# A change to a kernel

A Trainium2 kernel in raw Bass. Each change is traced through the code before it is run; then its result is given, and at the end why.

## The inputs

From the reference program:

~~~python
D_MODEL = 1024
BATCH = 1
SEQ = 256
DEPTH = 2
DEC_BATCH = 8
DEC_SEQ = 8
PAST_LEN = 2048
PAGE_SIZE = 128
N_MEM = 256
D_A = 512
K_A = 31
D_B = 1024
K_B = 4
H_B = 8
BW_B = D_B // H_B
LRU_C = 8.0
D_C = 512
H_C = 4
DH_C = D_C // H_C
N_BRANCH = 3
D_IN = 2 * D_A + 2 * D_B + D_C + N_BRANCH * D_MODEL
SPLITS = (2 * D_A, 2 * D_A + D_B, 2 * D_A + 2 * D_B, 2 * D_A + 2 * D_B + D_C)
D_FF = 2816
N_EXPERTS = 8
TOP_K = 2
D_FF_E = 2816
N_DENSE = (DEPTH + 1) // 2
N_MOE = DEPTH // 2
ALPHA = (2.0 * DEPTH) ** 0.25
BETA = (8.0 * DEPTH) ** -0.25
LN_EPS = 1e-5
kernel_name = 'hybrid_conv_rglru_memxattn_decoder_step'
~~~

The reference program's inputs, by name, type and shape:

~~~text
x_prompt: float32 [1, 256, 1024]
x_sample: float32 [8, 8, 1024]
state_conv_a: float32 [2, 8, 30, 512]
state_conv_b: float32 [2, 8, 3, 1024]
state_rglru: float32 [2, 8, 1024]
cache_mem_k: float32 [2, 8, 256, 4, 128]
cache_mem_v: float32 [2, 8, 256, 4, 128]
mem_prompt: float32 [1, 256, 1024]
w_in: float32 [2, 1024, 6656]
b_in: float32 [2, 6656]
w_conv_a: float32 [2, 31, 512]
b_conv_a: float32 [2, 512]
ln_a_g: float32 [2, 512]
ln_a_b: float32 [2, 512]
w_a_out: float32 [2, 512, 1024]
w_conv_b: float32 [2, 4, 1024]
b_conv_b: float32 [2, 1024]
w_rg_a: float32 [2, 8, 128, 128]
b_rg_a: float32 [2, 1024]
w_rg_x: float32 [2, 8, 128, 128]
b_rg_x: float32 [2, 1024]
lru_lambda: float32 [2, 1024]
w_b_out: float32 [2, 1024, 1024]
w_mem_kv: float32 [2, 1024, 1024]
w_c_out: float32 [2, 512, 1024]
w_mix_out: float32 [2, 1024, 1024]
ln1_g: float32 [2, 1024]
ln1_b: float32 [2, 1024]
w_ff_gate: float32 [1, 1024, 2816]
w_ff_up: float32 [1, 1024, 2816]
w_ff_down: float32 [1, 2816, 1024]
w_router: float32 [1, 1024, 8]
b_router: float32 [1, 8]
w_e_gate: float32 [1, 8, 1024, 2816]
w_e_up: float32 [1, 8, 1024, 2816]
w_e_down: float32 [1, 8, 2816, 1024]
ln2_g: float32 [2, 1024]
ln2_b: float32 [2, 1024]
~~~

## The kernel

This version passes the check below. Parts that the changes do not touch are left out, as marked.

~~~python
from contextlib import ExitStack
import concourse.bass as bass
from concourse import mybir
F32 = mybir.dt.float32
F32R = mybir.dt.float32r
I32 = mybir.dt.int32
U32 = mybir.dt.uint32
ALU = mybir.AluOpType
ACT = mybir.ActivationFunctionType
AX = mybir.AxisListType
P = 128
DEPTH = 2
D = 1024
KT = D // P
SEQ, DEC, DSEQ = 256, 8, 8
NSAMP = DEC * DSEQ
T = SEQ + NSAMP
TOK = [0, 128, T - 128]
DUP = 64
# ... lines 20 to 25 left out
D_FF = 2816
FT = D_FF // P
NE = 8
CAP = T // 2
CAP_B = CAP - P
NO_ROW = 4096
ALPHA = (2.0 * DEPTH) ** 0.25
EPS = 1e-5
QSCALE = float(P) ** -0.5
LN_STEPS = len(TOK)
HIST = 1 + JB + 2 + JA
SLOTS = 6
# ... lines 38 to 40 left out
UNIT = 1024
SBUF_FIRST, SBUF_END = 16512, 229344
BANKS = 8
TURN = (2, 0, 1)
MEAN_AFTER = 2
TAIL, HEAD = T, T + NSAMP
# ... lines 47 to 62 left out
CHUNKS = [[2 * j, 2 * j + 1] for j in range(5)] + [[FT // 2 - 1]]
NJ = len(CHUNKS)
POSITIONS = []
for _j, _pairs in enumerate(CHUNKS):
    POSITIONS += [("gate", _f) for _f in _pairs] + [("up", _f) for _f in _pairs]
# ... lines 68 to 75 stand in the diff
RING_ROW = {_s: _n for _n, _s in enumerate(dict.fromkeys(SLOT_OF))}
E_RING = 6
SPLIT_AHEAD, LOAD_AHEAD = 5, 10
BANK_G, BANK_U, BANK_T, BANK_X, BANK_D, BANK_DB = 0, 1, 2, 3, 4, 6
XT_TILES = [(BANK_G, 0, 3), (BANK_X, 3, 3), (BANK_U, 6, 2)]
def unit_at(n):
    kind, f = POSITIONS[n]
    return {"gate": 4 * f, "up": 4 * f + 2, "down": 2 * FT + 2 * f}[kind]
def before_in_slot(m):
    q = m - 1
    while SLOT_OF[q % NPOS] != SLOT_OF[m % NPOS]:
        q -= 1
# ... lines 88 to 93 stand in the diff
class Tile:
    def __init__(self, bank, use):
        self.bank, self.use, self.done = bank, use, None
class Plan:
# ... lines 98 to 114 left out
        for key in closes:
# ... lines 116 to 123 left out
    def rows(self, l, name, n_units):
# ... lines 125 to 137 left out
def make_plan():
    p = Plan()
    for l in range(DEPTH):
# ... lines 141 to 166 left out
        first = p.unit_of[l, "zb", 0]
# ... lines 168 to 216 left out
def trunk(nc, x0, x0T, chan, rows, hist, stream, router_w, router_b, experts,
# ... lines 218 to 221 left out
    with ExitStack() as ctx:
        sbuf_at = [SBUF_FIRST]
        def place(name, shape, at, dt=F32):
            return nc.alloc_sbuf_tensor_at(name, shape, dt, offset=at)
        def sb(name, shape, dt=F32):
            n = 4
            for d in shape[1:]:
                n *= d
            at = sbuf_at[0]
            sbuf_at[0] += (n + 31) // 32 * 32
            assert sbuf_at[0] <= SBUF_END, name
            return place(name, shape, at, dt)
        def sem(name):
            return ctx.enter_context(nc.semaphore(name))
        psum = ctx.enter_context(nc.psum_tensor("psum", [P, BANKS, 512], F32))
# ... lines 237 to 241 left out
        xth_at = sbuf_at[0]
        xTh = sb("xTh", [P, KT, T], F32R)
        xtl_at = sbuf_at[0]
# ... lines 245 to 248 left out
        ident = sb("ident", [P, P])
# ... lines 250 to 258 left out
        slot = sb("slot", [P, 3, 2 * NE + 1])
        share_of = sb("share_of", [P, 3, 2 * NE + 1])
        values = sb("values", [P, 3, 3])
        rows_in = sb("rows_in", [P, 2], U32)
        rows_next = sb("rows_next", [P, 2], U32)
# ... lines 264 to 270 stand in the diff
        out_acc = nc.dram_tensor("out_acc", [T, D], F32, kind="Internal").ap()
        ARENA = 28248
        arena_at = sbuf_at[0]
        arena = sb("arena", [P, ARENA])
        off = [0]
        def cut(n, a=None):
            at = off[0]
            off[0] += n
            assert off[0] <= ARENA
            v = arena[:, at:at + n]
            return v.rearrange("p (a b) -> p a b", a=a) if a else v
# ... lines 282 to 286 left out
        def share(n, *names):
            at = arena_at + 4 * off[0]
# ... lines 289 to 326 left out
        off[0] = 0
        hidden = place("hidden", [P, FT, 2 * T], arena_at, F32R)
# ... lines 329 to 332 left out
        off[0] = ARENA - 4 * JB * T - T
        xaff = cut(3 * T, 3)
        lo_rows = gg_flat[:, 0:D]
        off[0] = 0
        wph = place("wph", [P, E_RING, PAIR], arena_at, F32R)
        wpl = place("wpl", [P, E_RING, PAIR], arena_at + 4 * E_RING * PAIR, F32R)
        off[0] = 2 * E_RING * PAIR
# ... lines 340 to 348 stand in the diff
        wr = cut(KT * NE, KT)
        brow = cut(NE)
        lgT = cut(T)
        lg = cut(3 * NE, 3)
        top = cut(3 * 8, 3)
# ... lines 354 to 358 left out
        hit = cut(3 * NE, 3)
        count = cut(NE)
        nmax = cut(2)
        rows_b = lnp[:, 0, :]
        zero = place("zero", [P, 512], lnp_at + 4 * (D + 3 * CAP), F32R)
# ... lines 364 to 369 stand in the diff
        stats = sb("stats", [P, 3, 2, 6])
        mv = sb("mv", [P, 3, 4])
        lamw = sb("lamw", [P, 6, DEPTH, JB])
        topi = sb("topi", [P, 3, 8], U32)
        slot_full = [sem(f"slot_full{s}") for s in range(SLOTS)]
        e_full = [sem(f"e_full{s}") for s in range(E_RING)]
        hi_e, lo_e, mm_e = sem("hi_e"), sem("lo_e"), sem("mm_e")
        sig_done, gated_done, hid_done = sem("sig_done"), sem("gated_done"), sem("hid_done")
# ... lines 378 to 388 stand in the diff
        evac = [sem(f"evac{b}") for b in range(BANKS)]
        x_in, par_in = sem("x_in"), sem("par_in")
# ... lines 391 to 406 left out
        const_step, const_ready = sem("const_step"), sem("const_ready")
# ... lines 408 to 485 left out
        def ring_place(m):
            r = RING_ROW[SLOT_OF[m % NPOS]]
            return e_ring[:, (n_units + 2 * r) % SLOTS // 2 if r < SLOTS // 2 else r]
# ... lines 489 to 501 left out
        def used(eng, kind, f, i):
            eng.wait_ge(mm_e, i * NPOS + (AT[kind, f] + 1))
# ... lines 504 to 533 left out
        def _(sp):
            for u in range(n_units):
                if u - SLOTS in plan.split:
                    sp.wait_ge(lo_done, plan.split[u - SLOTS] + 1)
                elif u - SLOTS in mem_units:
                    sp.wait_ge(meml_ready, mem_units.index(u - SLOTS) + 1)
                elif u >= SLOTS:
                    sp.wait_ge(mm_done, plan.unit_done[u - SLOTS])
                sp.dma_start(ring[:, u % SLOTS, :], stream[plan.stands_at.get(u, u)]).then_inc(slot_full[u % SLOTS], 16)
                if u == 0:
                    for k in range(0, KT, 4):
                        sp.dma_start(cb[:, k:k + 4], x0T[:, k:k + 4]).then_inc(xt_in[k // 4], 16)
            def load(m, e, i=0):
# ... lines 547 to 582 stand in the diff
            sp.wait_ge(out_moved, nv * 32 + 48)
            for t in TURN:
                r = DUP if t == 2 else 0
                sp.dma_start(x[r:P, t, :], out_acc[TOK[t] + r:TOK[t] + P]).then_inc(acc_back[t], 16)
            for m, t in enumerate(TURN):
                r = DUP if t == 2 else 0
                sp.wait_ge(x_ready, LN_STEPS * (2 * DEPTH - 1) + m + 1)
                sp.dma_start(y[TOK[t] + r:TOK[t] + P], x[r:P, t, :]).then_inc(y_out, 16)
            sp.wait_ge(y_out, 48)
        @block.gpsimd
        def _(pool):
            pool.dma_start(par[:], chan.rearrange("l p c -> p l c")).then_inc(par_in, 16)
            pool.memset(ones[:], 1.0).then_inc(const_step, 1)
            pool.memset(ident[:], 0.0).then_inc(const_step, 1)
            pool.iota(iota[:], pattern=[[1, CAP]], base=0, channel_multiplier=0,
                      allow_small_or_imprecise_dtypes=True).then_inc(const_ready, 1)
            for t, r0 in enumerate(TOK):
                pool.iota(token[:, t:t + 1], pattern=[[1, 1]], base=r0, channel_multiplier=1,
                          allow_small_or_imprecise_dtypes=True).then_inc(const_ready, 1)
            pool.wait_ge(const_step, 2)
            pool.affine_select(out=ident[:], in_=ident[:], compare_op=ALU.not_equal, fill=1.0, base=0,
                               pattern=[[-1, P]], channel_multiplier=1).then_inc(const_ready, 1)
            pool.affine_select(out=upper[:], in_=ones[:], compare_op=ALU.is_gt, fill=0.0, base=0,
                               pattern=[[1, P]], channel_multiplier=-1).then_inc(const_ready, 1)
            for l in range(DEPTH):
                if l:
                    pool.wait_ge(xn_ready, LN_STEPS * 2 * l)
                pool.dma_start(small[:], hist[l, :, JA * DEC * (K_A - 1):]).then_inc(hist_small_in, 16)
                pool.dma_start(gg_flat[:, 0:JA * DEC * (K_A - 1)], hist[l, :, 0:JA * DEC * (K_A - 1)])\
# ... lines 612 to 623 left out
                pool.dma_start(lnp[:], rows[l, 0:2].partition_broadcast(P)).then_inc(ln_in, 16)
# ... lines 625 to 660 left out
                if l < DEPTH - 1:
                    pool.dma_start(lnp[:], rows[l, 2:4].partition_broadcast(P)).then_inc(ln_in, 16)
            for t, r in ((0, 0), (1, 0), (2, DUP)):
                pool.dma_start(x_rows[TOK[t] + r:TOK[t] + P], x[r:P, t, :]).then_inc(out_moved, 16)
            pool.wait_ge(out_moved, 48)
            pool.wait_ge(xt_done, 3)
            for t in range(3):
                pool.tensor_scalar(x[:, t, :], x[:, t, :], ALPHA, None, ALU.mult).then_inc(x_scaled, 1)
            pool.wait_ge(x_scaled, 3)
            for t, r in ((0, 0), (1, 0), (2, DUP)):
                pool.dma_start(out_acc[TOK[t] + r:TOK[t] + P], x[r:P, t, :]).then_inc(acc_in, 16)
            def fetch(i):
                pool.wait_ge(idx_done, i + 1)
                pool.sem_inc(fetch_begun, 1)
                pool.indirect_dma_start(rows_a, None, x_rows, bass.IndirectOffsetOnAxis(ap=rows_in[:, 0:1], axis=0),
                                        bounds_check=T - 1, oob_is_err=False).then_inc(rows_landed, 16)
                pool.indirect_dma_start(rows_b[0:CAP_B], None, x_rows,
                                        bass.IndirectOffsetOnAxis(ap=rows_in[0:CAP_B, 1:2], axis=0),
                                        bounds_check=T - 1, oob_is_err=False).then_inc(rows_landed, 16)
            pool.wait_ge(acc_in, 48)
            pool.wait_ge(nv_ready, 1)
            nv = pool.value_load(nvi[0:1, 0:1], min_val=NE, max_val=2 * NE)
# ... lines 683 to 698 stand in the diff
            pool.dma_start(lnp[:], rows[DEPTH - 1, 2:4].partition_broadcast(P)).then_inc(ln_in, 16)
            pool.wait_ge(h_out, 16 * DEPTH)
# ... lines 701 to 704 left out
        def _(act):
# ... lines 706 to 711 left out
            for _ in range(10):
                act.sem_inc(act_placed, 1)
            make_hi(act, queue.pop(0))
            for k in range(KT):
                act.wait_ge(xt_in[k // 4], 16)
                act.copy(xTh[:, k], cb[:, k]).then_inc(xth_ready, 1)
# ... lines 718 to 729 left out
            def turned_hi(l, name, ln, first):
                for k in range(KT):
                    if k % 2 == 0:
                        filled(act, l, name, k)
                        if k >= 3:
                            act.wait_ge(xtl_ready, first + k - 2)
                        frees(act.activation(xaff[:, k % 3], bank(l, name, k)[:, 0:T], ACT.Identity,
                                             scale=col(l, ln + "_g", k), bias=col(l, ln + "_b", k)), l, name, k)
                    emptied(act, l, name, k)
                    act.copy(xTh[:, k], xaff[:, k % 3]).then_inc(xth_ready, 1)
# ... lines 740 to 747 left out
            for l in range(DEPTH):
# ... lines 749 to 770 left out
                def exponentials(n):
# ... lines 772 to 774 left out
                    frees(act.activation(pp[:, n], bank(*key)[:, 0:N_MEM], ACT.Exp, bias=stat[:, 20 + n:21 + n],
                                         scale=QSCALE, accum_out=stat[:, 30 + n:31 + n]), *key)
# ... lines 777 to 833 left out
                for n in range(JB):
                    emptied(act, l, "rg", n)
                    act.activation(aa[:, n], rr[:, n], ACT.Exp,
                                   scale=spl[:, JB * l + n:JB * l + n + 1]).then_inc(a_ready, 1)
                for n in range(KT):
                    gates_of(0, n, "yc")
                    for m in range(2 * n, min(2 * n + 2, JB)):
                        act.wait_ge(a_ready, JB * l + m + 1)
                        act.activation(rr[:, m], rr[:, m], ACT.Tanh,
                                       scale=spl[:, JB * l + m:JB * l + m + 1]).then_inc(tanh_done, 1)
# ... lines 844 to 850 left out
                for n in range(KT):
                    gates_of(1, n, "ya")
                    act.wait_ge(hg_ready, JB * l + n + 1)
                    act.copy(hgh[:, n], gg[:, n]).then_inc(hgh_ready, 1)
                for n in range(KT):
                    split_for(tile_of(l, "yb", n).done)
                    act.wait_ge(mg_ready, KT * l + n + 1)
                    act.copy(merged[:, n, HEAD:2 * T], mg[:, n, 0:SEQ]).then_inc(mgh_ready, 1)
                    act.copy(merged[:, n, TAIL:HEAD], mg[:, n, SEQ:T]).then_inc(mgh_ready, 1)
                split_for(last_rows(l, "mix", KT))
                layer_norm_std(act, 2 * l, l, "mix", one_ahead)
                if l % 2 == 0:
                    turned_hi(l, "xt", "ln1", KT)
                    for f in range(FT):
# ... lines 865 to 868 left out
                        act.activation(dsig[:, f % 2], bank(l, "g", f)[:, 0:T], ACT.Sigmoid).then_inc(dsig_ready, 1)
# ... lines 870 to 885 left out
            frees(act.copy(lgT[0:NE], bank("router")[0:NE, 0:T]), "router")
            expert_hi(act, 1)
            act.wait_ge(top_ready, 1)
            act.activation(gate2[:, :, 1], gate2[:, :, 0], ACT.Exp).then_inc(exp_ready, 1)
# ... lines 890 to 925 stand in the diff
                for n, (kind, f) in enumerate(POSITIONS):
                    j = f // 2
                    begins, ends = f == CHUNKS[j][0], f == CHUNKS[j][-1]
                    if kind == "gate" and begins and j == NJ - 1:
# ... lines 930 to 937 stand in the diff
                    if n == AT["down", CHUNKS[NJ - 2][0]]:
                        rows_hi(i + 1, 0)
                        hidden_hi(NJ - 1)
                    if n == AT["down", CHUNKS[NJ - 2][-1]]:
                        rows_hi(i + 1, 1)
                        rows_hi(i + 1, 2)
# ... lines 944 to 951 stand in the diff
            turns(act, turn)
# ... lines 953 to 959 stand in the diff
                steps[0] += 1
                ins.then_inc(dve_step, 1)
                dve.wait_ge(dve_step, steps[0])
            def mac(out, in0, scalar, in1):
                return dve.scalar_tensor_tensor(out=out, in0=in0, scalar=scalar, in1=in1, op0=ALU.mult, op1=ALU.add)
# ... lines 965 to 990 left out
            def turned_lo(l, name, ln, first):
                def low(k):
                    dve.wait_ge(xth_ready, first + k + 1)
                    dve.tensor_tensor(xTl[:, k], xaff[:, k % 3], xTh[:, k].bitcast(F32), ALU.subtract)\
                       .then_inc(xtl_ready, 1)
                for k in range(KT):
                    filled(dve, l, name, k)
                    if k % 2:
                        if k >= 3:
                            dve.wait_ge(xtl_ready, first + k - 2)
# ... lines 1001 to 1007 left out
            def residual(n, l, name):
                for order, t in enumerate(TURN):
                    for c in range(2):
# ... lines 1011 to 1014 left out
                        at = slice(DUP if t == 2 else 0, P)
# ... lines 1016 to 1029 left out
            def hidden_lo(f):
# ... lines 1031 to 1033 left out
                dve.tensor_tensor(hidden[:, f, SEQ:T], dh[:, f % 2, SEQ:T], hidden[:, f, TAIL:HEAD].bitcast(F32),
                                  ALU.subtract).then_inc(dhl_ready, 1)
# ... lines 1036 to 1042 left out
            for k in range(KT):
                dve.wait_ge(xth_ready, k + 1)
                dve.tensor_tensor(xTl[:, k], cb[:, k], xTh[:, k].bitcast(F32), ALU.subtract).then_inc(xtl_ready, 1)
                if k == 3:
# ... lines 1047 to 1052 stand in the diff
            dve.tensor_tensor(lamw[:, 0], lam, lamw[:, 2], ALU.min).then_inc(spl_ask, 1)
            dve.wait_ge(spl_exp, 1)
            link(dve.tensor_scalar(lamw[:, 0], lamw[:, 1], 2.0, None, ALU.add))
# ... lines 1056 to 1068 left out
            for l in range(DEPTH):
# ... lines 1070 to 1086 left out
                for j in range(JA):
                    if j == 3:
                        for n, u in enumerate(mem_units[2 * l:2 * l + 2]):
                            dve.wait_ge(memh_ready, 2 * l + n + 1)
                            dve.tensor_tensor(meml[:, 4 * n:4 * n + 4].rearrange("p a b -> p (a b)"),
                                              ring[:, u % SLOTS, :],
                                              memh[:, 4 * n:4 * n + 4].rearrange("p a b -> p (a b)").bitcast(F32),
                                              ALU.subtract).then_inc(meml_ready, 1)
# ... lines 1095 to 1211 left out
                for u in range(4):
# ... lines 1213 to 1218 left out
                    if u:
                        for n in (2 * u - 2, 2 * u - 1):
                            add_gated(0, "ya", n, mg_part)
                        for q in ((0, 1), (2, ), (3, ))[u - 1]:
                            p2, at = slice(2 * q, 2 * q + 2), slice(2 * q * T, 2 * q * T + 2 * T)
# ... lines 1224 to 1289 left out
            dve.memset(gate_next[:], 0.0)
            dve.memset(ys_b, 0.0)
            dve.memset(zero[:].bitcast(F32), 0.0)
            dve.memset(rows_in[:], 0)
            dve.memset(rows_next[:], 0)
            dve.wait_ge(lg_zero, 1)
            dve.wait_ge(const_ready, 6)
            dve.wait_ge(router_in, 32)
            filled(dve, "logits")
            for t in range(3):
                ins = dve.tensor_tensor(lg[:, t, :], bank("logits")[:, NE * t:NE * t + NE], brow, ALU.add)
            frees(ins, "logits")
            emptied(dve, "logits")
# ... lines 1303 to 1309 left out
            dve.tensor_tensor(gate2[:, :, 0:1], top[:, :, 1:2], top[:, :, 0:1], ALU.subtract).then_inc(top_ready, 1)
# ... lines 1311 to 1338 left out
            dve.tensor_scalar(nvi[:], nmax[:, 1:2], float(NE), None, ALU.add).then_inc(nv_ready, 1)
# ... lines 1340 to 1346 left out
            def choose(i):
                dve.tensor_copy(values[:, :, 2:3], share_of[:, :, bass.ds(i, 1)])
                for t in range(3):
                    dve.tensor_scalar(pick[:, t, :], iota[:], slot[:, t, bass.ds(i, 1)], None,
                                      ALU.is_equal).then_inc(pick_ready, 1)
            def rows_chosen(i, chosen):
                dve.wait_ge(idx_mm, i + 1)
# ... lines 1354 to 1369 stand in the diff
            for m in range(2):
                expert_lo(dve, m)
            for n in range(3):
                rows_lo(0, n)
            rows_chosen(0, psum[:, BANK_T, 0:6])
            for m in range(2, SPLIT_AHEAD):
                expert_lo(dve, m)
            def turn(i, big):
                def gate_chunk(j):
# ... lines 1379 to 1386 stand in the diff
                def up_chunk(j):
                    w = 2 * P * len(CHUNKS[j])
                    used(dve, "up", CHUNKS[j][-1], i)
                    dve.wait_ge(gated_done, i * NJ + (j + 1))
# ... lines 1391 to 1403 stand in the diff
                           .then_inc(hid_done, 1)
# ... lines 1405 to 1414 stand in the diff
                for n, (kind, f) in enumerate(POSITIONS):
                    j = f // 2
                    begins, ends = f == CHUNKS[j][0], f == CHUNKS[j][-1]
                    if n == AT["gate", 2]:
                        dve.tensor_copy(gate_out[:], gate_next[:]).then_inc(gate_cur, 1)
                        dve.tensor_copy(rows_out[:], rows_next[:]).then_inc(scur_done, 1)
                        dve.wait_ge(gate_cur, i + 1)
                        dve.wait_ge(scur_done, i + 1)
# ... lines 1423 to 1430 left out
                    if n == 0:
                        dve.wait_ge(idx_done, i + 1)
                        choose(i + 1)
                    if kind == "gate" and begins and 0 < j < NJ - 1:
                        hidden_lo(j - 1)
                    if n == AT["down", CHUNKS[NJ - 2][0]]:
                        rows_lo(i + 1, 0)
                        hidden_lo(NJ - 1)
# ... lines 1439 to 1455 stand in the diff
            for t in TURN:
                dve.wait_ge(acc_back[t], 16)
                spread(n, x, t)
            for m, t in enumerate(TURN):
                dve.wait_ge(var_ready, 3 * n + m + 1)
                dve.scalar_tensor_tensor(out=x[:, t, :], in0=x[:, t, :], scalar=mv[:, t, 0:1], in1=lnp[:, 0, :],
                                         op0=ALU.subtract, op1=ALU.mult).then_inc(xc_ready, 1)
# ... lines 1463 to 1467 left out
        def _(pe):
            def product(out, lhs, rhs, k, n, **kw):
                return pe.matmul(out, lhs, rhs, start=(k == 0), stop=(k == n - 1), **kw)
            def step(ins):
                ins.then_inc(mm_done, 1)
            def blocks(key, hi, lo, width, kt=KT, unit=None, turned=None):
                h, low = (v.rearrange("p (k n) -> p k n", n=P) for v in (unit or parts(pe, *key)))
                take(pe, *key)
                for k in range(kt):
                    if turned is not None:
                        pe.wait_ge(xtl_ready, turned + k + 1)
# ... lines 1479 to 1483 left out
            def rows_of(l, name, nk, both, made):
                def unit(k, t):
                    h, low = parts(pe, l, name, k)
                    r0 = TOK[t]
                    for c in range(2):
                        out, cs = bank(l, name, 2 * t + c), slice(512 * c, 512 * c + 512)
# ... lines 1490 to 1494 left out
                        lo, hi = both[:, k, r0:r0 + P], both[:, k, HEAD + r0:HEAD + r0 + P]
# ... lines 1496 to 1526 left out
            for l in range(DEPTH):
# ... lines 1528 to 1534 left out
                for c in range(4):
                    h, low = parts(pe, l, "v", c)
                    for m in range(2):
                        if c == 0:
                            take(pe, l, "v", m)
                        for k in (2 * c, 2 * c + 1):
                            out, cs = bank(l, "v", m), slice(512 * (k % 2), 512 * (k % 2) + 512)
# ... lines 1542 to 1595 left out
                for br, yk in BRANCHES:
# ... lines 1597 to 1622 left out
                    hi, lo = (oTh, oTl) if br == 2 else (sah, sal)
                    for n in range(KT):
                        if n % 2 == 0:
                            h, low = parts(pe, l, yk, n // 2)
# ... lines 1627 to 1639 left out
                if l % 2 == 0:
# ... lines 1641 to 1644 left out
                    rows_of(l, "down", FT, hidden, lambda f: pe.wait_ge(dhl_ready, f + 1))
# ... lines 1646 to 1662 left out
            for s in range(3):
                ins = product(bank("pos")[:, 3 * NE:4 * NE], ones[:], hit[:, s], s, 3)
            step(ins)
            def choose(i, chosen):
                pe.wait_ge(pick_ready, i * 3 + 3)
# ... lines 1668 to 1674 stand in the diff
                pe.wait_ge(rows_landed, i * 32)
                for k in range(k0, k0 + nk):
                    c = CAP * (k - k0)
                    pe.transpose(psum[:, b, c:c + P], rows_a[:, P * k:P * k + P], ident[:])
# ... lines 1679 to 1692 left out
            def turn(i, big):
                def split_of(kind, f, n, at):
                    m = AT[kind, f]
                    pe.wait_ge(lo_e, at + (m + n))
                    s = SLOT_OF[m]
                    return [v[:, s:s + n].rearrange("p s (u c) -> p (s u) c", u=2) for v in (wph, wpl)]
                def triple(out, hi, lo, h, low, first, final):
# ... lines 1700 to 1709 stand in the diff
                    for k in range(KT):
                        ks = slice(P * k, P * k + P)
                        if kind == "gate" and j == 0 and k in (0, 3, 6):
                            pe.wait_ge(xel_done, i * 3 + (k // 3 + 1))
                        ins = triple(psum[:, b, 0:2 * P * n], xe[:, k, HI_A], xe[:, k, LO_A], h[:, :, ks],
                                     low[:, :, ks], k == 0, k == KT - 1)
                        if k == 4 and halfway:
# ... lines 1717 to 1766 stand in the diff
                with pe.Fori(0, NJ - 2) as j:
                    at, done = i * NPOS + j * MID, i * NJ + j
                    pe.wait_ge(gated_done, done + 1)
# ... lines 1770 to 1807 stand in the diff
    k, n = w.shape
    return w.reshape(k // P, P, n // P, P).transpose(2, 1, 0, 3).reshape(n // P, P, k)
# ... lines 1810 to 1815 left out
def _mix_units(a, l):
# ... lines 1817 to 1825 left out
    both = lambda x, y: np.stack([x, y], 1).reshape(-1, P, UNIT)
    gate = [win[ZM + KT * br:ZM + KT * br + KT] for br in range(3)]
# ... lines 1828 to 1871 left out
~~~

## The check

Each version is built for the chip and then run in the instruction-level simulator with its race detector on. The run must end, and the outputs must be finite and agree with the reference within bounds. A version can fail by a data race, a semaphore race, a deadlock, NaN or inf, wrong values, a read of memory that it has not written, or a refusal by the build. The simulator fills memory that was never written with NaN and refuses most reads of bytes that still belong to an earlier tile. The race detector takes semaphore waits and drains, with what follows from them, as order. Queue order serves between TensorE's matmuls and transposes, except in the row-tile case below; on another engine it does not order a compute instruction's write after an earlier compute instruction's read, whatever the distance. It also counts as data races, when nothing orders them, two engines on one PSUM bank and 32-partition quadrant, reads included; two matmuls from different row tiles of one tiling mode into one bank and quadrant; and two Pool instructions in which different Q7 cores both read or both write the same 16 partitions, the cores being counted from each operand's start partition. A wait on an engine's compute instruction covers its earlier compute instructions. Most reads of SBUF or PSUM bytes last written under another tensor's name are refused, padding included.

## Change 1, to the kernel above

~~~diff
--- before.py
+++ after.py
@@ -68,8 +68,9 @@
     POSITIONS += [("down", _f) for _f in (CHUNKS[_j - 1] if _j else [])]
 POSITIONS += [("down", _f) for _f in CHUNKS[-1]]
 NPOS = len(POSITIONS)
-HI_A, HI_B, LO_B, LO_A = slice(0, P), slice(P, CAP), slice(CAP, CAP + CAP_B), slice(CAP + CAP_B, 2 * CAP)
-BOTH_B, HI = slice(P, CAP + CAP_B), slice(0, CAP)
+HI_A, ALL_B, LO_A = slice(0, P), slice(P, CAP), slice(CAP + CAP_B, 2 * CAP)
+GROUPS = P // CAP_B
+D_OF = D // GROUPS
 AT = {_key: _n for _n, _key in enumerate(POSITIONS)}
 MID = 3 * len(CHUNKS[0])
 SLOT_OF = [1, 2, 3, 4] + (NJ - 2) * [0, 1, 2, 3, 4, 5] + [1, 2, 3, 0, 5]
@@ -88,6 +89,12 @@
     return q
 def fills_of(slot, n=NPOS):
     return sum(s == slot for s in SLOT_OF[:n])
+FIRST_LOADS = [m for m in range(LOAD_AHEAD) if SLOT_OF[m] not in SLOT_OF[:m]]
+TURN_LOADS = sorted((m for m in range(2 * NPOS) if 0 <= before_in_slot(m) < NPOS and SLOT_OF[m % NPOS] in SLOT_OF[:m]),
+                    key=before_in_slot)
+LAST_LOADS = [m for m in TURN_LOADS if m < NPOS]
+assert sorted(LAST_LOADS + FIRST_LOADS) == list(range(NPOS)) and len(TURN_LOADS) == NPOS
+assert sorted(m - NPOS for m in TURN_LOADS if m >= NPOS) == FIRST_LOADS
 assert len(SLOT_OF) == NPOS
 assert all(m - before_in_slot(m) >= SPLIT_AHEAD for m in range(NPOS))
 ZA_U, ZA_G, ZB, ZG, ZQ, ZM = 0, JA, 2 * JA, 2 * JA + JB, 2 * JA + 2 * JB, 2 * JA + 2 * JB + JC
@@ -264,7 +271,7 @@
         rows_out = sb("rows_out", [P, 2], U32)
         gate_next = sb("gate_next", [P, 2])
         gate_out = sb("gate_out", [P, 2])
-        turn_end = sb("turn_end", [P, 1])
+        group_at = sb("group_at", [P, 1])
         turn_top = sb("turn_top", [P, 1])
         size = sb("size", [P, 2 * NE], I32)
         x_rows = nc.dram_tensor("x_rows", [T, D], F32, kind="Internal").ap()
@@ -340,9 +347,8 @@
         sg_e = cut(512)
         h_e = cut(512)
         ys_a = arena[:, off[0] - 1024:off[0]]
-        gate_b = cut(512)
-        sg_b = cut(512)
-        ys_b = arena[:, off[0] - 1024:off[0]]
+        ys_b = cut(512)[:, 0:D_OF]
+        sg_b = cut(512)[:, 0:P]
         h_b = cut(512)
         rows_a = cut(D)
         off[0] = 2 * E_RING * PAIR
@@ -364,6 +370,8 @@
         pick = lnp[:, 1, 0:3 * CAP].rearrange("p (t c) -> p t c", t=3)
         xe = place("xe", [P, KT, 2 * CAP], xth_at, F32R)
         hT = place("hT", [P, 2, 4, 2 * CAP], xtl_at, F32R)
+        xe_b = place("xe_b", [P, KT, 2 * CAP], xth_at)[:, :, ALL_B]
+        hT_b = place("hT_b", [P, 2, 4, 2 * CAP], xtl_at)[:, :, :, ALL_B]
         xT = place("xT", [P, KT, T], xtl_at)
         e_ring = place("e_ring", [P, E_RING, 2, UNIT], ring_at)
         eps_c = sb("eps_c", [P, 1])
@@ -378,11 +386,9 @@
         ht_done, hth_done, htl_done = sem("ht_done"), sem("hth_done"), sem("htl_done")
         xt_done, xeh_done, xel_done = sem("xt_done"), sem("xeh_done"), sem("xel_done")
         idx_mm, idx_done, rows_landed = sem("idx_mm"), sem("idx_done"), sem("rows_landed")
-        out_moved, ys_done, turn_done, scur_done = (sem("out_moved"), sem("ys_done"), sem("turn_done"),
-                                                    sem("scur_done"))
+        out_moved, ys_done, scur_done = sem("out_moved"), sem("ys_done"), sem("scur_done")
         acc_back = [sem(f"acc_back{t}") for t in range(3)]
-        x_scaled, acc_in, gate_cur, ys_sum = sem("x_scaled"), sem("acc_in"), sem("gate_cur"), sem("ys_sum")
-        hb_ready, hb_sum = sem("hb_ready"), sem("hb_sum")
+        x_scaled, acc_in, gate_cur = sem("x_scaled"), sem("acc_in"), sem("gate_cur")
         fetch_begun, scatter_begun = sem("fetch_begun"), sem("scatter_begun")
         xc_ready = sem("xc_ready")
         mm_done = sem("mm_done")
@@ -547,36 +553,41 @@
                 first = e * (3 * FT) + unit_at(m % NPOS)
                 sp.dma_start(ring_place(m), experts[bass.ds(first, 2)].rearrange("u p c -> p u c"))\
                   .then_inc(e_full[SLOT_OF[m % NPOS]], 16)
-            for m in range(LOAD_AHEAD):
+            for m in FIRST_LOADS:
                 r = RING_ROW[SLOT_OF[m]]
-                if SLOT_OF[m] in SLOT_OF[:m]:
-                    sp.wait_ge(lo_e, before_in_slot(m) + 1)
-                elif r < SLOTS // 2:
+                if r < SLOTS // 2:
                     for u in (n_units - SLOTS + 2 * r, n_units - SLOTS + 2 * r + 1):
                         sp.wait_ge(lo_done, plan.split[u] + 1)
                 else:
                     sp.wait_ge(mm_done, split_steps[-1])
                 load(m, 0)
-            def expert(i, e, last):
-                for m in range(LOAD_AHEAD, last):
-                    sp.wait_ge(lo_e, i * NPOS + (before_in_slot(m) + 1))
+            def expert(i, e, loads, big):
+                for m in loads:
+                    if big:
+                        sp.wait_ge(mm_e, i * NPOS + (before_in_slot(m) + 1))
+                    else:
+                        sp.wait_ge(lo_e, i * NPOS + (before_in_slot(m) + 1))
                     load(m, e + 1 if m >= NPOS else e)
             def free_after(i):
                 for m in range(NPOS, NPOS + SPLIT_AHEAD):
                     sp.wait_ge(lo_e, i * NPOS + before_in_slot(m) + 1)
                     sp.sem_inc(e_full[SLOT_OF[m % NPOS]], 16)
-            with sp.Fori(0, NE - 1) as i:
-                expert(i, i, LOAD_AHEAD + NPOS)
-            expert(NE - 1, NE - 1, NPOS)
             sp.wait_ge(nv_ready, 1)
             nv = sp.value_load(nvi[0:1, 0:1], min_val=NE, max_val=2 * NE)
+            with sp.Fori(0, NE - 1) as i:
+                n = sp.value_load(size[0:1, bass.ds(i, 1)], min_val=0, max_val=1)
+                with sp.If(n > 0):
+                    expert(i, i, TURN_LOADS, True)
+                with sp.Else():
+                    expert(i, i, TURN_LOADS, False)
+            expert(NE - 1, NE - 1, LAST_LOADS, True)
             with sp.If(nv > NE):
-                for m in range(NPOS, NPOS + LOAD_AHEAD):
-                    sp.wait_ge(lo_e, (NE - 1) * NPOS + before_in_slot(m) + 1)
+                for m in FIRST_LOADS:
+                    sp.wait_ge(mm_e, (NE - 1) * NPOS + before_in_slot(NPOS + m) + 1)
                     load(m, 0)
                 with sp.Fori(NE, 2 * NE - 1) as i:
-                    expert(i, i - NE, LOAD_AHEAD + NPOS)
-                expert(2 * NE - 1, NE - 1, NPOS)
+                    expert(i, i - NE, TURN_LOADS, True)
+                expert(2 * NE - 1, NE - 1, LAST_LOADS, True)
                 free_after(2 * NE - 1)
             with sp.Else():
                 free_after(NE - 1)
@@ -683,16 +694,15 @@
             with pool.Fori(0, nv) as i:
                 fetch(i + 1)
                 pool.wait_ge(ys_done, i * 2 + 2)
-                pool.wait_ge(turn_done, i + 1)
                 pool.wait_ge(scur_done, i + 1)
                 pool.wait_ge(out_moved, i * 32 + 48)
                 pool.sem_inc(scatter_begun, 1)
                 pool.indirect_dma_start(out_acc, bass.IndirectOffsetOnAxis(ap=rows_out[:, 0:1], axis=0), ys_a, None,
                                         bounds_check=T - 1, oob_is_err=False, compute_op=ALU.add)\
                     .then_inc(out_moved, 16)
-                pool.indirect_dma_start(out_acc, bass.IndirectOffsetOnAxis(ap=rows_out[0:CAP_B, 1:2], axis=0),
-                                        ys_b[0:CAP_B], None,
-                                        bounds_check=T - 1, oob_is_err=False, compute_op=ALU.add)\
+                pool.indirect_dma_start(out_acc.rearrange("t (g c) -> (t g) c", g=GROUPS),
+                                        bass.IndirectOffsetOnAxis(ap=rows_out[:, 1:2], axis=0), ys_b, None,
+                                        bounds_check=GROUPS * T - 1, oob_is_err=False, compute_op=ALU.add)\
                     .then_inc(out_moved, 16)
             pool.wait_ge(xt_done, nv * 3 + 3)
             pool.sem_inc(fetch_begun, 1)
@@ -890,36 +900,29 @@
             def rows_hi(i, n):
                 b, k, nk = XT_TILES[n]
                 act.wait_ge(xt_done, i * 3 + (n + 1))
-                act.copy(xe[:, k:k + nk, HI], psum[:, b, 0:nk * CAP].rearrange("p (k c) -> p k c", k=nk))\
-                   .then_inc(xeh_done, 1)
+                turned = psum[:, b, 0:nk * CAP].rearrange("p (k c) -> p k c", k=nk)
+                act.copy(xe[:, k:k + nk, HI_A], turned[:, :, 0:P]).then_inc(xeh_done, 1)
             for n in range(3):
                 rows_hi(0, n)
             for m in range(2, SPLIT_AHEAD):
                 expert_hi(act, m)
             def turn(i, big):
                 act.activation(turn_top[0:1], ones[0:1, 0:1], ACT.Sigmoid)
-                if not big:
-                    act.sem_inc(hb_ready, NJ)
                 def gate_chunk(j):
                     w = 2 * P * len(CHUNKS[j])
                     used(act, "gate", CHUNKS[j][-1], i)
                     if big and j == 0:
                         act.wait_ge(out_moved, i * 32 + 48)
                     if big:
-                        act.copy(gate_b[0:CAP_B, 0:w], psum[CAP_B:2 * CAP_B, BANK_X, 0:w])
+                        rows = w // GROUPS
+                        act.activation(sg_b[0:rows], psum[0:rows, BANK_X, 0:P], ACT.Sigmoid)
                     act.activation((sg_e if big else h_b)[:, 0:w], psum[:, BANK_G, 0:w], ACT.Sigmoid)\
                        .then_inc(sig_done, 1)
-                def up_chunk(j):
-                    w = 2 * P * len(CHUNKS[j])
-                    act.wait_ge(gated_done, i * NJ + (j + 1))
-                    act.activation(sg_b[0:CAP_B, 0:w], gate_b[0:CAP_B, 0:w], ACT.Sigmoid)
-                    used(act, "up", CHUNKS[j][-1], i)
-                    act.copy(h_b[0:CAP_B, 0:w], psum[CAP_B:2 * CAP_B, BANK_T, 0:w]).then_inc(hb_ready, 1)
                 def hidden_hi(j):
                     nf = 2 * len(CHUNKS[j])
                     act.wait_ge(ht_done, i * NJ + (j + 1))
                     if big:
-                        act.copy(hT[:, j // (NJ - 1), 0:nf, HI_B],
+                        act.copy(hT_b[:, j // (NJ - 1), 0:nf],
                                  psum[:, BANK_U, 0:nf * CAP_B].rearrange("p (f c) -> p f c", f=nf))
                     act.copy(hT[:, j // (NJ - 1), 0:nf, HI_A],
                              psum[:, BANK_T, 0:nf * P].rearrange("p (f c) -> p f c", f=nf)).then_inc(hth_done, 1)
@@ -930,8 +933,6 @@
                         hidden_hi(j - 1)
                     if kind == "gate" and (begins if j == 0 else ends):
                         gate_chunk(j)
-                    if big and kind == "up" and ends:
-                        up_chunk(j)
                     expert_hi(act, n + SPLIT_AHEAD, i)
                     if kind == "gate" and begins and 0 < j < NJ - 1:
                         hidden_hi(j - 1)
@@ -944,8 +945,7 @@
                 act.wait_ge(gate_cur, i + 1)
                 used(act, "down", FT // 2 - 1, i)
                 if big:
-                    for c in range(2):
-                        act.copy(ys_b[0:CAP_B, 512 * c:512 * c + 512], psum[CAP_B:2 * CAP_B, BANK_DB + c, :])
+                    act.activation(ys_b, psum[:, BANK_DB, 0:D_OF], ACT.Copy, scale=gate_out[:, 1:2])
                 for c in range(2):
                     act.activation(ys_a[:, 512 * c:512 * c + 512], psum[:, BANK_D + c, :], ACT.Copy,
                                    scale=gate_out[:, 0:1]).then_inc(ys_done, 1)
@@ -953,7 +953,7 @@
             layer_norm_std(act, 2 * DEPTH - 1)
         @block.vector
         def _(dve):
-            for _ in range(24):
+            for _ in range(20):
                 dve.sem_inc(dve_placed, 1)
             steps = [0]
             def link(ins):
@@ -1047,6 +1047,8 @@
                     make_lo(dve, queue.pop(0))
             make_lo(dve, queue.pop(0))
             dve.memset(eps_c[:], EPS).then_inc(eps_ready, 1)
+            for g in range(GROUPS):
+                dve.memset(group_at[CAP_B * g:CAP_B * g + CAP_B], float(GROUPS * NO_ROW + g))
             dve.wait_ge(par_in, 16)
             lam = par[:, :, COL["lam"]:COL["lam"] + JB]
             link(dve.tensor_scalar(lamw[:, 2], lam, -1.0, None, ALU.mult))
@@ -1354,16 +1356,15 @@
                 dve.tensor_copy(rows_in[:, 0:1], chosen[:, 0:1])
                 dve.tensor_copy(rows_in[0:CAP_B, 1:2], chosen[0:CAP_B, 3:4])
                 dve.tensor_copy(gate_next[:, 0:1], chosen[:, 2:3])
-                dve.tensor_copy(gate_next[0:CAP_B, 1:2], chosen[0:CAP_B, 5:6])
+                dve.tensor_copy(gate_next[:, 1:2], chosen[:, 5:6])
                 dve.tensor_scalar(rows_next[:, 0:1], chosen[:, 1:2], float(NO_ROW), None, ALU.add)
-                dve.tensor_scalar(rows_next[0:CAP_B, 1:2], chosen[0:CAP_B, 4:5], float(NO_ROW), None,
-                                  ALU.add).then_inc(idx_done, 1)
+                dve.tensor_scalar(rows_next[:, 1:2], chosen[:, 4:5], float(GROUPS), group_at[:, 0:1],
+                                  ALU.mult, ALU.add).then_inc(idx_done, 1)
             def rows_lo(i, n):
                 b, k, nk = XT_TILES[n]
                 dve.wait_ge(xeh_done, i * 3 + (n + 1))
                 turned = psum[:, b, 0:nk * CAP].rearrange("p (k c) -> p k c", k=nk)
-                dve.tensor_tensor(xe[:, k:k + nk, LO_B], turned[:, :, P:CAP], xe[:, k:k + nk, HI_B].bitcast(F32),
-                                  ALU.subtract)
+                dve.tensor_copy(xe_b[:, k:k + nk], turned[:, :, P:CAP])
                 dve.tensor_tensor(xe[:, k:k + nk, LO_A], turned[:, :, 0:P], xe[:, k:k + nk, HI_A].bitcast(F32),
                                   ALU.subtract).then_inc(xel_done, 1)
             choose(0)
@@ -1379,8 +1380,8 @@
                     w = 2 * P * len(CHUNKS[j])
                     dve.wait_ge(sig_done, i * NJ + (j + 1))
                     if big:
-                        dve.tensor_tensor(gate_b[0:CAP_B, 0:w], psum[0:CAP_B, BANK_X, 0:w], gate_b[0:CAP_B, 0:w],
-                                          ALU.add)
+                        rows = w // GROUPS
+                        dve.tensor_tensor(sg_b[0:rows], psum[0:rows, BANK_X, 0:P], sg_b[0:rows], ALU.mult)
                     sg = sg_e if big else h_b
                     dve.tensor_tensor(sg[:, 0:w], psum[:, BANK_G, 0:w], sg[:, 0:w], ALU.mult)\
                        .then_inc(gated_done, 1)
@@ -1391,13 +1392,9 @@
                     if j == 0:
                         dve.wait_ge(out_moved, i * 32 + 48)
                     if big:
-                        dve.wait_ge(hb_ready, i * NJ + (j + 1))
-                        dve.tensor_tensor(gate_b[0:CAP_B, 0:w], gate_b[0:CAP_B, 0:w], sg_b[0:CAP_B, 0:w], ALU.mult)
-                        dve.tensor_tensor(h_b[0:CAP_B, 0:w], psum[0:CAP_B, BANK_T, 0:w], h_b[0:CAP_B, 0:w], ALU.add)\
-                           .then_inc(hb_sum, 1)
-                        dve.tensor_tensor(h_e[:, 0:w], psum[:, BANK_U, 0:w], sg_e[:, 0:w], ALU.mult)
-                        dve.wait_ge(hb_sum, i * NJ + (j + 1))
-                        dve.tensor_tensor(h_b[0:CAP_B, 0:w], h_b[0:CAP_B, 0:w], gate_b[0:CAP_B, 0:w], ALU.mult)\
+                        rows = w // GROUPS
+                        dve.tensor_tensor(h_b[0:rows, 0:P], psum[0:rows, BANK_T, 0:P], sg_b[0:rows], ALU.mult)
+                        dve.tensor_tensor(h_e[:, 0:w], psum[:, BANK_U, 0:w], sg_e[:, 0:w], ALU.mult)\
                            .then_inc(hid_done, 1)
                     else:
                         dve.tensor_tensor(h_e[:, 0:w], psum[:, BANK_U, 0:w], h_b[:, 0:w], ALU.mult)\
@@ -1405,10 +1402,6 @@
                 def hidden_lo(j):
                     nf = 2 * len(CHUNKS[j])
                     dve.wait_ge(hth_done, i * NJ + (j + 1))
-                    if big:
-                        dve.tensor_tensor(hT[:, j // (NJ - 1), 0:nf, LO_B],
-                                          psum[:, BANK_U, 0:nf * CAP_B].rearrange("p (f c) -> p f c", f=nf),
-                                          hT[:, j // (NJ - 1), 0:nf, HI_B].bitcast(F32), ALU.subtract)
                     dve.tensor_tensor(hT[:, j // (NJ - 1), 0:nf, LO_A],
                                       psum[:, BANK_T, 0:nf * P].rearrange("p (f c) -> p f c", f=nf),
                                       hT[:, j // (NJ - 1), 0:nf, HI_A].bitcast(F32), ALU.subtract).then_inc(htl_done, 1)
@@ -1439,17 +1432,6 @@
                     if n == AT["down", CHUNKS[NJ - 2][-1]]:
                         rows_lo(i + 1, 1)
                         rows_lo(i + 1, 2)
-                if big:
-                    dve.wait_ge(ys_done, i * 2 + 2)
-                    for c in range(2):
-                        dve.tensor_tensor(ys_b[0:CAP_B, 512 * c:512 * c + 512], psum[0:CAP_B, BANK_DB + c, :],
-                                          ys_b[0:CAP_B, 512 * c:512 * c + 512], ALU.add).then_inc(ys_sum, 1)
-                    dve.wait_ge(ys_sum, i * 2 + 2)
-                    dve.tensor_scalar(ys_b[0:CAP_B], ys_b[0:CAP_B], gate_out[0:CAP_B, 1:2], None, ALU.mult)
-                else:
-                    dve.sem_inc(hb_sum, NJ)
-                    dve.sem_inc(ys_sum, 2)
-                dve.memset(turn_end[:], 0.0).then_inc(turn_done, 1)
             turns(dve, turn)
             n = 2 * DEPTH - 1
             dve.wait_ge(ln_in, 16 * (n + 1))
@@ -1668,7 +1650,9 @@
                 for t in range(3):
                     product(chosen[:, 0:3], pick[:, t, 0:P], values[:, t, :], t, 3)
                 for t in range(3):
-                    ins = product(chosen[0:CAP_B, 3:6], pick[:, t, P:CAP], values[:, t, :], t, 3)
+                    for g in range(GROUPS):
+                        ins = product(chosen[CAP_B * g:CAP_B * g + CAP_B, 3:6], pick[:, t, P:CAP], values[:, t, :],
+                                      t, 3)
                 ins.then_inc(idx_mm, 1)
             def rows_turned(i, n):
                 b, k0, nk = XT_TILES[n]
@@ -1700,10 +1684,6 @@
                     pe.matmul(out, hi, h, start=first, stop=False, skip_group_check=True)
                     pe.matmul(out, lo, h, start=False, stop=False, skip_group_check=True)
                     return pe.matmul(out, hi, low, start=False, stop=final, skip_group_check=True)
-                def packed(bank_b, cs, both, hi, h, low, first, final):
-                    pe.matmul(psum[0:2 * CAP_B, bank_b, cs], both, h, start=first, stop=final, skip_group_check=True)
-                    return pe.matmul(psum[0:CAP_B, bank_b, cs], hi, low, start=False, stop=final,
-                                     skip_group_check=True)
                 def into(kind, j, b, at, halfway=None):
                     n = len(CHUNKS[j])
                     h, low = split_of(kind, CHUNKS[j][0], n, at)
@@ -1717,50 +1697,51 @@
                             halfway()
                     if not big:
                         ins.then_inc(mm_e, n)
-                def into_b(kind, j, b, at):
-                    n = len(CHUNKS[j])
-                    h, low = split_of(kind, CHUNKS[j][0], n, at)
+                def into_b(kind, j, b):
+                    weight = [ring_place(AT[kind, f])[:, u] for f in CHUNKS[j] for u in range(2)]
                     for k in range(KT):
-                        ks = slice(P * k, P * k + P)
-                        ins = packed(b, slice(0, 2 * P * n), xe[:, k, BOTH_B], xe[:, k, HI_B], h[:, :, ks],
-                                     low[:, :, ks], k == 0, k == KT - 1)
-                    ins.then_inc(mm_e, n)
+                        for g, w in enumerate(weight):
+                            ins = pe.matmul(psum[CAP_B * g:CAP_B * g + CAP_B, b, 0:P], xe_b[:, k],
+                                            w[:, P * k:P * k + P], start=(k == 0), stop=(k == KT - 1),
+                                            skip_group_check=True)
+                    ins.then_inc(mm_e, len(CHUNKS[j]))
                 def clear_down():
                     for c in range(2):
                         pe.matmul(psum[:, BANK_D + c, :], zero[:, 0:P], zero[:], start=True, stop=False,
                                   skip_group_check=True)
-                        if big:
-                            pe.matmul(psum[0:2 * CAP_B, BANK_DB + c, :], zero[:, 0:2 * CAP_B], zero[:], start=True,
-                                      stop=False, skip_group_check=True)
+                    if big:
+                        pe.matmul(psum[:, BANK_DB, 0:D_OF], zero[:, 0:P], zero[:, 0:D_OF], start=True, stop=False,
+                                  skip_group_check=True)
                 def down(f, at, hidden):
                     h, low = split_of("down", f, 1, at)
                     for u in range(2):
-                        th = hidden[:, 2 * (f % 2) + u]
+                        th, th_b = hidden[0][:, 2 * (f % 2) + u], hidden[1][:, 2 * (f % 2) + u]
                         final = f == FT // 2 - 1 and u == 1
                         for c in range(2):
                             cs = slice(512 * c, 512 * c + 512)
                             ins = triple(psum[:, BANK_D + c, :], th[:, HI_A], th[:, LO_A], h[:, u, cs], low[:, u, cs],
                                          False, final)
-                            if big:
-                                ins = packed(BANK_DB + c, slice(0, 512), th[:, BOTH_B], th[:, HI_B], h[:, u, cs],
-                                             low[:, u, cs], False, final)
+                        for g in range(GROUPS if big else 0):
+                            ins = pe.matmul(psum[CAP_B * g:CAP_B * g + CAP_B, BANK_DB, 0:D_OF],
+                                            th_b,
+                                            ring_place(AT["down", f])[:, u, D_OF * g:D_OF * g + D_OF],
+                                            start=False, stop=final, skip_group_check=True)
                     ins.then_inc(mm_e, 1)
                 def turn_hidden(nf, at):
                     pe.wait_ge(hid_done, at)
                     for n in range(nf):
                         ins = pe.transpose(psum[:, BANK_T, P * n:P * n + P], h_e[:, P * n:P * n + P], ident[:])
                     if big:
-                        for n in range(nf):
-                            ins = pe.transpose(psum[:, BANK_U, CAP_B * n:CAP_B * n + CAP_B],
-                                               h_b[0:CAP_B, P * n:P * n + P], ident[0:CAP_B, 0:CAP_B])
+                        rows = CAP_B * nf
+                        ins = pe.transpose(psum[:, BANK_U, 0:rows], h_b[0:rows, 0:P], ident[0:rows, 0:rows])
                     ins.then_inc(ht_done, 1)
                 begin = i * NPOS
                 into("gate", 0, BANK_G, begin)
                 if big:
-                    into_b("gate", 0, BANK_X, begin)
+                    into_b("gate", 0, BANK_X)
                 into("up", 0, BANK_U, begin)
                 if big:
-                    into_b("up", 0, BANK_T, begin)
+                    into_b("up", 0, BANK_T)
                 pe.wait_ge(gated_done, i * NJ + 1)
                 clear_down()
                 choose(i + 1, psum[:, BANK_X, 0:6])
@@ -1770,38 +1751,38 @@
                     into("gate", 1, BANK_G, at, lambda: turn_hidden(4, done + 1))
                     if big:
                         pe.wait_ge(idx_done, i + 2)
-                        into_b("gate", 1, BANK_X, at)
+                        into_b("gate", 1, BANK_X)
                         pe.wait_ge(htl_done, done + 1)
                     into("up", 1, BANK_U, at)
                     if big:
-                        into_b("up", 1, BANK_T, at)
+                        into_b("up", 1, BANK_T)
                     else:
                         pe.wait_ge(htl_done, done + 1)
                     for f in CHUNKS[0]:
-                        down(f, at, hT[:, 0])
+                        down(f, at, (hT[:, 0], hT_b[:, 0]))
                 last = i * NJ + (NJ - 1)
                 pe.wait_ge(gated_done, last)
                 into("gate", NJ - 1, BANK_G, begin, lambda: turn_hidden(4, last))
                 if big:
-                    into_b("gate", NJ - 1, BANK_X, begin)
+                    into_b("gate", NJ - 1, BANK_X)
                     pe.wait_ge(htl_done, last)
                 into("up", NJ - 1, BANK_U, begin)
                 if big:
-                    into_b("up", NJ - 1, BANK_T, begin)
+                    into_b("up", NJ - 1, BANK_T)
                 else:
                     pe.wait_ge(htl_done, last)
-                down(FT // 2 - 3, begin, hT[:, 0])
+                down(FT // 2 - 3, begin, (hT[:, 0], hT_b[:, 0]))
                 pe.wait_ge(gated_done, last + 1)
                 rows_turned(i + 1, 0)
                 turn_hidden(2, last + 1)
-                down(FT // 2 - 2, begin, hT[:, 0])
+                down(FT // 2 - 2, begin, (hT[:, 0], hT_b[:, 0]))
                 rows_turned(i + 1, 1)
                 if big:
                     pe.wait_ge(htl_done, last + 1)
                 rows_turned(i + 1, 2)
                 if not big:
                     pe.wait_ge(htl_done, last + 1)
-                down(FT // 2 - 1, begin, hT[:, 1])
+                down(FT // 2 - 1, begin, (hT[:, 1], hT_b[:, 1]))
             turns(pe, turn)
     return nc
 def _blocks(w):
~~~

### Trace

1. Hunks in the diff's order.
- Constants: HI_B, LO_B, BOTH_B go; ALL_B = 128:160. CAP = 160, CAP_B = 32, so GROUPS = 4 and D_OF = 256.
- FIRST_LOADS, TURN_LOADS, LAST_LOADS and asserts on SLOT_OF.
- `group_at` [P,1] replaces `turn_end`. Arena: `gate_b` goes; `ys_b`, `sg_b` become narrow cuts.
- `xe_b`, `hT_b`: F32 names over the bytes of `xe`, `hT`.
- Semaphores turn_done, ys_sum, hb_ready, hb_sum go.
- SP: loads are reordered, wait on mm_e or lo_e, and read `size`.
- Pool: no turn_done wait; the second scatter uses 128 rows of 256 columns.
- ACT: rows_hi covers only HI_A, up_chunk goes, sigmoid straight to `sg_b`, `ys_b` scaled here.
- DVE: dve_placed 24 to 20, `group_at` memsets, rows_chosen, rows_lo, gate and up chunks, hidden_lo, turn tail.
- PE: choose over four groups, into_b, clear_down, down, turn_hidden in BANK_X, BANK_T, BANK_U, BANK_DB.

2. Load lists. NPOS = 4 + 24 + 5 = 33. SLOT_OF starts 1,2,3,4,0,1,2,3,4,5, so FIRST_LOADS = 0,1,2,3,4,9. TURN_LOADS holds 5..8 and 10..32 (27) plus 33,34,35,36,37,42, whose predecessors are 28,29,30,26,31,32. That is 33 entries; all three asserts hold.

3. Can a load overwrite `e_ring` while PE reads it? PE now reads it in `into_b` and `down`. A big turn waits `mm_e >= i*NPOS + before + 1`; in big turns mm_e rises by 2 on into_b's last matmul and by 1 on the last matmul of `down`. Position 0's slot is refilled by m = 5 at mm_e >= 1, met by 2 after both gate units. A middle one, m = 36, waits 27; the last, m = 42, waits 33. In a small turn only the splits read the ring, so lo_e suffices. Turns NE-1 and later always use mm_e.

4. Does waiting on mm_e close a cycle? The split of m at step m-5 refills the `wph` slot that position before(m) used, so it cannot precede PE's use of that slot either. At n = 0 ACT passes mm_e >= 2 and then splits m = 5, whose load needs only 1. In TURN_LOADS and LAST_LOADS every load queued ahead of m's has a smaller predecessor. In a small turn m = 32 (predecessor 27) stands behind 36 (predecessor 26), which needs lo_e 27, reached long before. No cycle appears.

5. SP waits `nv_ready` with only positions 0..4 and 9 loaded. Code ahead of the turns splits at most SPLIT_AHEAD = 5 positions, 0..4, so the router is not held. `size` is read on that wait; its writer is left out. A wait on nv_ready covers DVE's earlier instructions, and nothing printed puts `size` later. Position 9 enters row 5 under `mm_done >= split_steps[-1]` alone, earlier than before; rows 3 and 4 use that same wait. What stood in row 5 is left out.

6. Does PE see the ring data? `split_of` waits lo_e for the chunk before into_b or down, and the low split follows that slot's load. The DMA wrote under `e_ring`, and PE reads it by the same name.

7. Names of `xe_b`, `hT_b`. DVE writes `xe_b` columns 128:160 by tensor_copy and PE reads them by that name; ACT writes `hT_b` and PE reads it. HI_A and LO_A (0:128, 192:320) stay under the old names and do not overlap. Both operands of each new product are F32. That matters: the Trainium skill's PSUM page says float32r matmuls force the column group to all four, and here no float32r matmul targets a single 32-column tile.

8. into_b. For a chunk of four units g = 0..3, output is `psum[32g:32g+32, b, 0:128]`, K = 128, M = 32, N = 128. Each start clears bits in its own bank and quadrant, so four open groups do not disturb one another. The last chunk has 2 units, rows = 256//4 = 64. All use row tile 0, so no row-tile conflict arises.

9. choose. `chosen[:, 0:3]` is complete before the 3:6 groups begin; the starts clear only bits. Groups g = 0..3 interleave over t, without skip_group_check. Could the check object? The zero regions are distinct quadrants, so by the printed rule each group is well formed; the exact check is not shown. All 128 partitions of 3:6 are written before DVE reads them.

10. Index arithmetic. `chosen*4 + (16384 + g)` with chosen = row - 4096 gives 4*row + g. An empty place gives 16384 + g, above the bound 1279. out_acc seen as [1280, 256] agrees with partition 32g + c holding token c, columns 256g on. `down` multiplies by ring columns 256g:256g+256, the same g. The `group_at` memsets start at 0,32,64,96, and the following `link` waits behind them.

11. Hidden path. ACT writes `sg_b`, then sig_done on the next activation; DVE multiplies in place, then gated_done; up_chunk waits gated_done before reading `sg_b`. h_b takes one PSUM and one SBUF input. hid_done sits on the later h_e instruction, so it covers h_b. The transpose of [rows,128] with ident[0:rows,0:rows] gives column 32g + c, matching ACT's "(f c)" view. For j+1, ACT overwrites `sg_b` only after mm_e, behind PE's hid_done wait at k == 4.

12. Banks. BANK_X: ACT, then DVE, then gated_done before choose; into_b waits idx_done i+2; the next turn's k = 6 waits xel_done i*3+3. BANK_T and BANK_U in a big turn: transposes come after hid_done, refills after htl_done, which follows ACT's hth_done. BANK_DB: cleared over 256 columns after gated_done; ACT's read in the previous turn precedes its sig_done. rows_lo starts after xeh_done, so the two readers of a bank are ordered.

13. Removed waits. DVE no longer writes `ys_b` in a turn; ACT writes it before the ys_a activations, so ys_done >= i*2+2 covers it. The next ACT write follows the big turn's out_moved wait. In small turns the second scatter reads zeros or old finite bytes with out-of-range indices. rows_out is rewritten at n = 4, after up_chunk(0) has waited out_moved. No printed wait on a removed semaphore remains.

14. Does dve_placed at 20 starve a wait? None is printed, and four memsets are added where four increments go. Arena cuts still total three times 512, so no growth. `h_b` keeps 512 columns for the small turn.

15. Weighing. Layout, indices, bank handovers and removed semaphores close on printed lines. What remains is the interleaved group check in choose, the unseen writer of `size` and the early load of row 5; none is shown to fail. The riskiest new access is PE's direct read of `e_ring`, closed by `sp.wait_ge(mm_e, i * NPOS + (before_in_slot(m) + 1))`. The forecast is a pass.

Verdict before the run: it passes the check (chance of passing: 79 in 100).

### Result

The version passed the check. It also gave the right result on a Trainium2 chip.

## Why change 1 passed

A near version failed with a data race:

~~~text
RaceCondition: Serialization hazard (Pool instruction with Q7 core 2 writing SBUF partitions 32-47 then Pool instruction with Q7 core 0 writing SBUF partitions 32-47): the earlier instruction is Pool instruction #14 and engine Pool is only synchronized with Pool instructions through #7 when the current instruction issues; two Q7 cores both reading, or both writing, the same 16 SBUF partitions at the same time can corrupt data and hang the Pool engine (seen on trn2 hardware). Make the Pool engine wait for the earlier instruction's completion before it issues the current one.
Earlier instruction:
[cut]
~~~

From that version to this one:

~~~diff
--- before.py
+++ after.py
@@ -616,6 +616,4 @@
             pool.affine_select(out=upper[:], in_=ones[:], compare_op=ALU.is_gt, fill=0.0, base=0,
                                pattern=[[1, P]], channel_multiplier=-1).then_inc(const_ready, 1)
-            for g in range(GROUPS):
-                pool.memset(group_at[CAP_B * g:CAP_B * g + CAP_B], float(GROUPS * NO_ROW + g)).then_inc(const_ready, 1)
             for l in range(DEPTH):
                 if l:
@@ -956,5 +954,5 @@
         @block.vector
         def _(dve):
-            for _ in range(24):
+            for _ in range(20):
                 dve.sem_inc(dve_placed, 1)
             steps = [0]
@@ -1050,4 +1048,6 @@
             make_lo(dve, queue.pop(0))
             dve.memset(eps_c[:], EPS).then_inc(eps_ready, 1)
+            for g in range(GROUPS):
+                dve.memset(group_at[CAP_B * g:CAP_B * g + CAP_B], float(GROUPS * NO_ROW + g))
             dve.wait_ge(par_in, 16)
             lam = par[:, :, COL["lam"]:COL["lam"] + JB]
@@ -1296,5 +1296,5 @@
             dve.memset(rows_next[:], 0)
             dve.wait_ge(lg_zero, 1)
-            dve.wait_ge(const_ready, 6 + GROUPS)
+            dve.wait_ge(const_ready, 6)
             dve.wait_ge(router_in, 32)
             filled(dve, "logits")
~~~

The change needs a new per-partition constant, `group_at`, built in four 32-partition pieces starting at 0, 32, 64 and 96. The near version built them with `pool.memset`.

The rule comes from the check and the message: two Q7 cores may not both write the same 16 partitions unordered, with cores counted from each operand's start. A piece starting at 32 gives core 0 partitions 32-47. An earlier Pool write starting at 0 and at least 48 partitions wide gives them to core 2. That earlier one, #14, is likely the `affine_select` into `upper`; the message as printed does not name the tensors. Pool was synchronized with itself only through #7: the last wait printed before the new memsets, `pool.wait_ge(const_step, 2)`, covers only the memsets of `ones` and `ident`, and no wait stood between the `affine_select` into `upper` and the new memsets.

Here `dve.memset(group_at[CAP_B * g:CAP_B * g + CAP_B], float(GROUPS * NO_ROW + g))` issues them on VectorE, which has no Q7 cores. The next `link(...)` waits for its own later instruction, and a wait covers the engine's earlier ones. So the bytes are written before `rows_chosen` reads `group_at[:, 0:1]` on the same engine.

`const_ready` returns to 6 increments: one `iota`, three token `iota`s and two `affine_select`s.

The values are right too: (row - 4096)·4 + 16384 + g = 4·row + g. An empty place gives at least 16384, above the bound 1279.

The trace in hindsight. The forecast was right. Step 10 decided it: it checked the four start partitions, the index sum and the `link` behind the memsets. It did not ask what those starts would mean on Pool, which is what the near version shows.

Step 3 is false in "mm_e rises by 2 on into_b's last matmul": the increment is `len(CHUNKS[j])`, which is 1 for the last chunk. The total per turn stays 33.

The run settles step 9's doubt about the interleaved groups (the check accepts them) and step 5's about row 5. The writer of `size` was left out, so step 5 rested partly on unseen code, as did step 13's place for `up_chunk(0)` before n = 4.

To carry over. When a change fills a constant in pieces that start at different partitions, check which engine writes them: on Pool, count the Q7 cores from each operand's start and look for a wait after any earlier wide write, and on any engine find the wait that covers the pieces before the first read.
